# A change to a kernel

A Trainium2 kernel in Tile. Each change is traced through the code before it is run; then its result is given, and at the end why.

## The inputs

From the reference program:

~~~python
D_MODEL = 1024
BATCH = 1
SEQ = 1024
DEPTH = 1
D_PLE = 256
RWKV_WIDTH = D_MODEL // 2
HEAD_SIZE = 64
N_HEADS = RWKV_WIDTH // HEAD_SIZE
POOL_WIDTH = D_MODEL - RWKV_WIDTH
POOL_WINDOWS = (2, 4, 8, 16)
N_POOL_GROUPS = len(POOL_WINDOWS)
POOL_GROUP = POOL_WIDTH // N_POOL_GROUPS
DECAY_LORA = 64
AAA_LORA = 64
GATE_LORA = 128
RWKV_SPLITS = (RWKV_WIDTH, 2 * RWKV_WIDTH, 3 * RWKV_WIDTH, 3 * RWKV_WIDTH + DECAY_LORA, 3 * RWKV_WIDTH + DECAY_LORA + AAA_LORA)
RWKV_IN = 3 * RWKV_WIDTH + DECAY_LORA + AAA_LORA + GATE_LORA
IN_WIDTH = RWKV_IN + POOL_WIDTH
D_FF = -(-8 * D_MODEL // (3 * 256)) * 256
ALPHA = (2.0 * DEPTH) ** 0.25
BETA = (8.0 * DEPTH) ** -0.25
LN_EPS = 1e-5
GN_EPS = 1e-5 * HEAD_SIZE
kernel_name = 'hybrid_rwkv7_pool_deepnorm'
_drawn_inputs = setup_inputs
def setup_inputs(seed: int = 0) -> dict:
    key = jax.random.key(seed)
    ks = jax.random.split(key, 32)
    f32 = jnp.float32
    L, D = DEPTH, D_MODEL
    def nrm(k, shape, scale):
        return jax.random.normal(k, shape, f32) * scale
    lin = jnp.linspace(0.0, 1.0, RWKV_WIDTH, dtype=f32)
    return {
        'x': nrm(ks[0], (BATCH, SEQ, D), 1.0),
        'p': nrm(ks[1], (L, BATCH, SEQ, D_PLE), 1.0),
        'ln_in_g': 1.0 + nrm(ks[2], (D,), 0.02),
        'ln_in_b': nrm(ks[3], (D,), 0.02),
        'w_in': nrm(ks[4], (L, D, IN_WIDTH), D ** -0.5),
        'mu_shift': jax.random.uniform(ks[5], (L, RWKV_IN), f32),
        'w0': (-6.0 + 5.0 * lin ** 0.85)[None, :] + nrm(ks[6], (L, RWKV_WIDTH), 0.1),
        'wl_up': nrm(ks[7], (L, DECAY_LORA, RWKV_WIDTH), 0.1 * DECAY_LORA ** -0.5),
        'a0': nrm(ks[8], (L, RWKV_WIDTH), 0.1),
        'al_up': nrm(ks[9], (L, AAA_LORA, RWKV_WIDTH), 0.1 * AAA_LORA ** -0.5),
        'gl_up': nrm(ks[10], (L, GATE_LORA, RWKV_WIDTH), GATE_LORA ** -0.5),
        'k_k': 0.85 + nrm(ks[11], (L, RWKV_WIDTH), 0.05),
        'k_a': 1.0 + nrm(ks[12], (L, RWKV_WIDTH), 0.05),
        'r_k': nrm(ks[13], (L, N_HEADS, HEAD_SIZE), 0.1),
        'lnx_g': 1.0 + nrm(ks[14], (L, RWKV_WIDTH), 0.02),
        'lnx_b': nrm(ks[15], (L, RWKV_WIDTH), 0.02),
        'pool_w': nrm(ks[16], (L, N_POOL_GROUPS, POOL_GROUP, POOL_GROUP), POOL_GROUP ** -0.5),
        'pool_scale': 1.0 + nrm(ks[17], (L, POOL_WIDTH), 0.1),
        'w_out': nrm(ks[18], (L, D, D), BETA * D ** -0.5),
        'ln1_g': 1.0 + nrm(ks[19], (L, D), 0.02),
        'ln1_b': nrm(ks[20], (L, D), 0.02),
        'ffn_gate': nrm(ks[21], (L, D, D_FF), D ** -0.5),
        'ffn_up': nrm(ks[22], (L, D, D_FF), D ** -0.5),
        'ffn_down': nrm(ks[23], (L, D_FF, D), BETA * D_FF ** -0.5),
        'pl_proj': nrm(ks[24], (L, D_PLE, D), BETA * D_PLE ** -0.5),
        'pl_gate': nrm(ks[25], (L, D, D), D ** -0.5),
        'ln2_g': 1.0 + nrm(ks[26], (L, D), 0.02),
        'ln2_b': nrm(ks[27], (L, D), 0.02),
    }
def setup_inputs(seed=0):
    import zlib
    import numpy as np
    out = dict(_drawn_inputs(seed))
    spreads = {}
    factors = {'ln_in_b': 2.889,
     'wl_up': 8.0,
     'a0': 7.12,
     'al_up': 7.602,
     'k_k': 8.0,
     'k_a': 6.015,
     'lnx_g': 22.424,
     'lnx_b': 22.735,
     'ln1_g': 2.8,
     'ln1_b': 2.901,
     'ln2_g': 7.852,
     'ln2_b': 8.736,
     'pool_scale': 2.856}
    for name, (base, spread) in spreads.items():
        noise = np.random.default_rng([zlib.crc32(name.encode()), seed]).standard_normal(out[name].shape)
        drawn = base * np.exp(spread * noise) if base else spread * noise
        out[name] = __import__('jax').numpy.asarray(drawn.astype(out[name].dtype))
    for name, factor in factors.items():
        out[name] = (out[name] * factor).astype(out[name].dtype)
    return out
~~~

## The kernel

This version passes the check below. Parts that the changes do not touch are left out, as marked.

~~~python
import math
from contextlib import ExitStack
import concourse.bass as bass
import concourse.tile as tile
from concourse import mybir
from concourse._compat import with_exitstack
from concourse.masks import make_identity
F32 = mybir.dt.float32
F32R = mybir.dt.float32r
AF = mybir.ActivationFunctionType
ALU = mybir.AluOpType
PSUM = bass.MemoryType.PSUM
DRAM = bass.MemoryType.DRAM
AX = mybir.AxisListType
T = 1024
OUT_K = [4, 5, 6, 7, 0, 1, 2, 3]
D = 1024
KT = 8
NP = 4
CH = 64
NC = 8
NFF = 22
PLE = 256
ALPHA = 2.0 ** 0.25
LN_EPS = 1e-5
GN_EPS = 1e-5 * 64
DECAY = [7.38403150e-01, -2.23932079e-01, 3.39554149e-02, -3.43247040e-03,
         2.60245296e-04, -1.58445669e-05, 7.95516283e-07]
MU, W0, A0, KK, KA, RK, LG, LB, PS, IG, IB, MG, MB = 0, 14, 18, 22, 26, 30, 34, 38, 42, 46, 54, 62, 70
NCOL = 78
def _no(*_):
    pass
@with_exitstack
def hybrid_layer(ctx, tc, x, pT, w_in, cols, rows, lora, gl, pool_w, w_out,
                 ff_gate, ff_up, ff_down, pl_proj, pl_gate, out, dbg=_no):
    nc = tc.nc
    V, S, G, PE = nc.vector, nc.scalar, nc.gpsimd, nc.tensor
    def mm(o, l, r, a, z):
        PE.matmul(o, lhsT=l, rhs=r, start=a, stop=z)
    def mul(o, a, b):
        V.tensor_tensor(o, a, b, ALU.mult)
    cp = ctx.enter_context(tc.tile_pool(name="const", bufs=1))
    dp = ctx.enter_context(tc.tile_pool(name="scr", bufs=2, space=DRAM))
    hp = ctx.enter_context(tc.tile_pool(name="act", bufs=4))
    pa = ExitStack()
    cq = pa.enter_context(tc.tile_pool(name="const2", bufs=1))
    ident = cp.tile([128, 128], F32, name="ident")
    make_identity(nc, ident)
    bones = cq.tile([128, 128], F32, name="bones")
# ... lines 50 to 52 left out
    jm = cq.tile([128, 128], F32, name="jm")
    V.tensor_scalar(jm, bones, 1.0 / 64, None, ALU.mult)
    cmat = cq.tile([128, 128], F32, name="cmat")
    V.tensor_tensor(cmat, ident, jm, ALU.subtract)
    gmask = cq.tile([128, 128], F32, name="gmask")
    bmask = cq.tile([128, 4], F32, name="bmask")
# ... lines 59 to 70 left out
    e0 = cq.tile([128, 65 * NC + 1], F32, name="e0")
    V.memset(e0, 0.0)
    V.memset(e0[:, 0:65 * NC + 1:65], 1.0)
    cnt = cq.tile([128, 16], F32, name="cnt")
    for j in range(16):
        V.memset(cnt[:, j:j + 1], 1.0 / (j + 1))
    epsl = cp.tile([128, 1], F32, name="epsl")
    V.memset(epsl, LN_EPS)
    epsg = cq.tile([128, 1], F32, name="epsg")
    V.memset(epsg, GN_EPS)
    qb = cq.tile([128, 2], F32, name="qb")
    V.memset(qb[:, 0:1], DECAY[5])
    V.memset(qb[:, 1:2], DECAY[0])
    col = cp.tile([128, NCOL], F32, name="col")
    nc.scalar.dma_start(col, cols)
    omu = cq.tile([128, 14], F32, name="omu")
    V.tensor_scalar(omu, col[:, MU:MU + 14], -1.0, 1.0, ALU.mult, ALU.add)
    nbias = cp.tile([128, 16], F32, name="nbias")
    V.tensor_scalar(nbias[:, 0:8], col[:, IB:IB + 8], -1.0, None, ALU.mult)
    V.tensor_scalar(nbias[:, 8:16], col[:, MB:MB + 8], -1.0, None, ALU.mult)
    hw0 = cq.tile([128, 8], F32, name="hw0")
    V.tensor_scalar(hw0, col[:, W0:W0 + 8], 0.5, None, ALU.mult)
    hka = cq.tile([128, 4], F32, name="hka")
    V.tensor_scalar(hka, col[:, KA:KA + 4], 0.5, None, ALU.mult)
    oka = cq.tile([128, 4], F32, name="oka")
    V.tensor_scalar(oka, col[:, KA:KA + 4], -0.5, 1.0, ALU.mult, ALU.add)
    lor = cq.tile([128, 512], F32, name="lor")
    glw = cq.tile([128, 512], F32, name="glw")
    h_d = dp.tile([T, D], F32, name="h_d", bufs=1)
    ya_d = dp.tile([NP, 128, T], F32, name="ya_d", bufs=1)
    yb_d = dp.tile([NP, 128, T], F32, name="yb_d", bufs=1)
    e_d = dp.tile([T, D], F32, name="e_d", bufs=1)
    pe_d = dp.tile([T, D], F32, name="pe_d", bufs=1)
    m_d = dp.tile([T, D], F32, name="m_d", bufs=1)
    a_d = dp.tile([7, NFF // 2, 128, 512], F32, name="a_d", bufs=1)
    rkv_d = dp.tile([3 * NP, 128, 512], F32, name="rkv_d", bufs=1)
    st8 = cq.tile([128, NP, 64], F32, name="st8")
    mmp = ctx.enter_context(tc.tile_pool(name="mm", bufs=3, space=PSUM))
    def act_tiles(nm):
        return [hp.tile([128, KT, 512], F32R, name=f"{nm}{i}", tag="act") for i in range(4)]
    hT = act_tiles("hT")
    def stats(pool, srcs):
        n = len(srcs)
        mv = pool.tile([128, 4, 2], F32, name="mv", tag="mv", bufs=2)
        for j, src in enumerate(srcs):
            st = pool.tile([128, 2, 6], F32, name="st", tag="st", bufs=2)
            for i in range(2):
                V.bn_stats(st[:, i, :], src[:, 512 * i:512 * i + 512])
            V.bn_aggr(mv[:, j, :], st.rearrange("p a b -> p (a b)"))
        var = mv[:, 0:n, 1]
        rs = pool.tile([128, 4], F32, name="rs", tag="rs", bufs=2)[:, 0:n]
        S.activation(rs, var, AF.Abs_reciprocal_sqrt, bias=epsl)
        sd = pool.tile([128, 4], F32, name="sd", tag="sd", bufs=2)[:, 0:n]
        V.scalar_tensor_tensor(sd, var, LN_EPS, rs, ALU.add, ALU.mult)
        V.scalar_tensor_tensor(sd, sd, -0.5, rs, ALU.mult, ALU.mult)
        V.scalar_tensor_tensor(rs, sd, 1.5, rs, ALU.add, ALU.mult)
        return [mv[:, j, 0:1] for j in range(n)], [rs[:, j:j + 1] for j in range(n)]
    def center(pool, xh, on_act):
        m, rs = stats(pool, xh)
        nm = pool.tile([128, 4], F32, name="nm", tag="nm", bufs=2)
        for j, xt in enumerate(xh):
            if j not in on_act:
                V.tensor_scalar(xt, xt, m[j], rs[j], ALU.subtract, ALU.mult)
                continue
            V.scalar_tensor_tensor(nm[:, j:j + 1], m[j], -1.0, rs[j], ALU.mult, ALU.mult)
            S.activation(xt, xt, AF.Identity, bias=nm[:, j:j + 1], scale=rs[j])
    def flip(xh, hl, g, b, tmp, lo):
        for k in range(KT):
            pt = mmp.tile([128, 512], F32, name="pt", tag="mm")
            for i in range(4):
                PE.transpose(pt[:, 128 * i:128 * i + 128], xh[i][:, 128 * k:128 * k + 128], ident)
            gc, bc = col[:, g + k:g + k + 1], col[:, b + k:b + k + 1]
            h, l = hl[0][k], hl[1][k]
            S.activation(h, pt, AF.Identity, bias=bc, scale=gc)
            hb = tmp()
            nb = 0 if g == IG else 8
            S.activation(hb, h.bitcast(F32), AF.Identity, bias=nbias[:, nb + k:nb + k + 1])
            (lo[k % 2]).scalar_tensor_tensor(l, pt, gc, hb, ALU.mult, ALU.subtract)
    with pa:
        s1 = pa.enter_context(tc.tile_pool(name="a1", bufs=2))
        s2 = pa.enter_context(tc.tile_pool(name="a2", bufs=2))
        zpool = ExitStack()
        s3 = zpool.enter_context(tc.tile_pool(name="a3", bufs=2, side="right"))
        pap = pa.enter_context(tc.tile_pool(name="pa", bufs=1, space=PSUM))
        pbp = pa.enter_context(tc.tile_pool(name="pb", bufs=2, space=PSUM))
        chp = pa.enter_context(tc.tile_pool(name="chp", bufs=1, space=PSUM))
        yp = pa.enter_context(tc.tile_pool(name="yp", bufs=1, space=PSUM))
        def psa(name):
            return pap.tile([128, 512], F32, name=name, tag="pa")
        def psb(name):
            return pbp.tile([128, 512], F32, name=name, tag="pb")
        KA_BUFS = 6
        def k2(name, dt=F32, w=512):
            return s1.tile([128, w], dt, name=name, tag="k2", bufs=KA_BUFS)
        def kb(name):
            return s1.tile([128, NC, 64], F32, name=name, tag="kb", bufs=3)
        rga = s1.tile([128, D], F32, name="rga", tag="bk", bufs=2)
        rba = s1.tile([128, D], F32, name="rba", tag="bk", bufs=2)
        xs = []
        def load_x(hf):
            for i in range(4):
                tt = 4 * hf + i
                if i % 2 == 0:
                    tag, n = (("ga", 2), ("ga", 2), ("gB", 1), ("gK", 1))[2 * hf + i // 2]
                    xt2 = s2.tile([128, 2, D], F32, name=f"x{tt}", tag=tag, bufs=n)
                xt = xt2[:, i % 2, :]
                nc.sync.dma_start(xt, x[128 * tt:128 * tt + 128, :])
                xs.append(xt)
        def norm_x(hf):
            center(s1, xs[4 * hf:4 * hf + 4], ())
            flip(xs[4 * hf:4 * hf + 4], [[t[:, k, :] for k in range(KT)] for t in hT[2 * hf:2 * hf + 2]], IG, IB, lambda: k2("ht"), (V, V))
        def keep_x(hf):
            for i in range(4):
                tt = 4 * hf + i
                E = V
                E.tensor_tensor(xs[tt], xs[tt], rga, ALU.mult)
                E.tensor_tensor(xs[tt], xs[tt], rba, ALU.add)
                nc.sync.dma_start(h_d[128 * tt:128 * tt + 128, :], xs[tt])
        def z_weights(j, pre=None):
            hs, ls = [], []
            pool, th, nh, tl, nl = pre or (s3, "wh", 2, "wl", 2)
            for q in range(2):
                wr = s3.tile([128, 4, 128], F32, name="wr", tag="wr", bufs=2)
                nc.sync.dma_start(wr, w_in[j, :, 4 * q:4 * q + 4, :])
                wh = pool.tile([128, 4, 128], F32R, name="wh", tag=th, bufs=nh)
                S.copy(wh, wr)
                wl = pool.tile([128, 4, 128], F32R, name="wl", tag=tl, bufs=nl)
                V.tensor_tensor(wl, wr, wh.bitcast(F32), ALU.subtract)
                hs.append(wh)
                ls.append(wl)
            return hs, ls
        def z_part(pz, w, q, hf):
            hs, ls = w
            hh, hl = hT[2 * hf], hT[2 * hf + 1]
            for i in range(4):
                k = 4 * q + i
                mm(pz, hs[q][:, i, :], hh[:, k, :], k == 0, False)
                mm(pz, hs[q][:, i, :], hl[:, k, :], False, False)
                mm(pz, ls[q][:, i, :], hh[:, k, :], False, k == KT - 1)
        def z_mm(j):
            w = z_weights(j)
            pz = [mmp.tile([128, 512], F32, name=f"pz{hf}", tag="mm") for hf in range(2)]
            for q in range(2):
                for hf in range(2):
                    z_part(pz[hf], w, q, hf)
            return pz
        def z_shift(j, dst, pz=None):
            pz = pz or z_mm(j)
            mu, om = col[:, MU + j:MU + j + 1], omu[:, j:j + 1]
            zc = s1.tile([128, 1], F32, name="zc", tag="zc", bufs=2)
            for hf in range(2):
# ... lines 222 to 225 left out
                if hf == 0:
                    S.copy(zc, pz[hf][:, 511:512])
                else:
                    V.scalar_tensor_tensor(d[:, 0:1], zc, mu, d[:, 0:1], ALU.mult, ALU.add)
        cut = [slice(0, 512), slice(512, 1024)]
        class Proj:
            def part(self, src, cs, h, l):
                r = kb("er").rearrange("p c t -> p (c t)")
                nc.sync.dma_start(r, src[:, cs])
                S.copy(h, r)
                V.tensor_tensor(l, r, h.bitcast(F32), ALU.subtract)
                return h, l
            def tokens(self, hf):
                t = s2.tile([128, 4, 512], F32R, name="eq", tag="kt", bufs=1)
                return [self.part(pT[128 * k:128 * k + 128], cut[hf], t[:, 2 * k, :], t[:, 2 * k + 1, :]) for k in range(2)]
            def weights(self, cf):
                res = []
                for k in range(2):
                    h, l = [s1.tile([128, 512], F32R, name="ew", tag=tag, bufs=n)
                            for tag, n in (("rkv", 6), ("rkv", 6)) if cf] or                            [s1.tile([128, 512], F32R, name="ew", tag=tag, bufs=2) for tag in ("ex", "fx")]
                    res.append(self.part(pl_proj[128 * k:128 * k + 128], cut[cf], h, l))
                return res
            def out(self, q, w, hf, cf):
                for i in range(4):
                    tsl = slice(128 * i, 128 * i + 128)
                    ps = psb("pe") if i % 2 else yp.tile([128, 512], F32, name="pe", tag="py")
                    for k in range(2):
                        mm(ps, q[k][0][:, tsl], w[k][0], k == 0, False)
                        mm(ps, q[k][0][:, tsl], w[k][1], False, False)
                        mm(ps, q[k][1][:, tsl], w[k][0], False, k == 1)
                    o = s2.tile([128, 512], F32, name="eo", tag="post", bufs=2)
                    S.copy(o, ps)
                    t0 = 512 * hf + 128 * i
                    nc.sync.dma_start(pe_d[t0:t0 + 128, cut[cf]], o)
            def begin(self):
                self.q, self.w0 = self.tokens(0), self.weights(0)
                self.out(self.q, self.w0, 0, 0)
            def rest(self):
                w1 = self.weights(1)
                self.out(self.q, w1, 0, 1)
                q = self.tokens(1)
                self.out(q, w1, 1, 1)
                self.out(q, self.w0, 1, 0)
        halves = lambda t: [t[:, 0:512], t[:, 512:1024]]
        lw = s1.tile([128, T], F32, name="lw", bufs=1)
        gs = s1.tile([128, T], F32, name="gs", bufs=1)
# ... lines 272 to 278 left out
        for hf in range(2):
            norm_x(hf)
            zp.append([mmp.tile([128, 512], F32, name="pz12", tag="mm"), psb("pz13")])
# ... lines 282 to 299 left out
        HR = [slice(0, 64), slice(64, 128)]
        def front(pair, q, p, s, r, k, v):
# ... lines 302 to 323 left out
            Ep = s2.tile([128, NC, 65], F32, name="Ep", tag="ep", bufs=1)
# ... lines 325 to 329 left out
            gi = s1.tile([128, NC, 1], F32, name="gi", tag="gi", bufs=2)
            V.reciprocal(gi, Ep[:, :, 64:65])
            ge = s1.tile([128, NC, 1], F32, name="ge", tag="ge", bufs=4)
# ... lines 333 to 349 left out
            bk = s1.tile([128, NC, 128], F32, name="bk", tag="bk", bufs=2)
# ... lines 351 to 359 left out
            bv = s2.tile([128, 512], F32, name="bv", tag="bv", bufs=4)
            V.tensor_tensor(bv, pb, v, ALU.mult)
            vt = s2.tile([128, NC, 64], F32, name="vt", tag="vt", bufs=4)
# ... lines 363 to 368 left out
        def gram(pr):
            gmb = gmask[:, None, :].to_broadcast([128, 4, 128])
            gx = [s2.tile([128, 2, NC, 128], F32, name=n, tag=n, bufs=1) for n in ("gB", "gK")]
            kt2 = s2.tile([128, 2, NC, 128], F32, name="kt", tag="kt", bufs=1)
# ... lines 373 to 393 left out
        def inverse(pr):
            gB = pr["gB"]
            abf = s1.tile([128, 272], F32, name="ab", tag="ab", bufs=1)
            ab = abf[:, 0:256].rearrange("b (s t) -> b s t", t=16)
            QR = HR
            for q in range(2):
# ... lines 400 to 403 left out
                dc = s1.tile([128, NC, 16], F32, name="dc", tag="dc", bufs=2)
                V.tensor_reduce(dc, dg.rearrange("p c (q t) -> p c t q", q=4), AX.X, ALU.add)
                d1 = dp.tile([NC, 128, 16], F32, name="d1", tag="d1", bufs=4)
# ... lines 407 to 409 left out
            eff = s1.tile([128, 528], F32, name="ef", tag="ef", bufs=1)
# ... lines 411 to 416 left out
            tm = s1.tile([128, 512], F32, name="tm", tag="kb", bufs=3)
            for t in range(1, 4):
# ... lines 419 to 421 left out
                V.tensor_reduce(e4[:, :, 0:t, t:t + 1], tv, AX.X, ALU.add)
            def off(lo, n):
                mi, hi = lo + n, lo + 2 * n
                tv = tm[:, 0:n * n * n].rearrange("b (i t s) -> b i t s", t=n, s=n)
# ... lines 426 to 439 left out
            EF = []
            for q in range(2):
                d2 = dp.tile([2 * NC, 128, 16], F32, name="d2", tag="d2", bufs=4)
                nc.sync.dma_start(d2.rearrange("(x c) (a i) t -> (c a) x (i t)", x=2, i=16), ef[QR[q]])
                cc = s1.tile([128, 2 * NC, 16], F32, name="cc", tag="cc", bufs=2)
                nc.sync.dma_start(cc, d2.rearrange("g p t -> p g t"))
                E_, F_ = [s1.tile([128, NC, 64], F32, name=n, tag=n, bufs=2) for n in ("ex", "fx")]
# ... lines 447 to 451 left out
            def diag(l, rr, nm):
                ps = psb(nm)
                for c in range(NC):
                    for R in HR:
                        mm(ps[R, 64 * c:64 * c + 64], l[R, c, :], rr[R, c, :], True, True)
                return v3(ps)
# ... lines 458 to 460 left out
            for i in range(3):
                for q, (E_, n1) in enumerate(EF):
                    pz = diag(n1, rr[q], "pzz")
                    if i != 1:
                        rr[q] = kb("rr") if i == 0 else gB[:, q, :, 0:64]
                    V.tensor_tensor(rr[q], pz, E_, ALU.add)
        def chain(pr):
# ... lines 468 to 470 left out
            vt = [d["vt"] for d in tk2]
            st = [[st8[:, p, :] if s else None for p in ps_]]
            st += [[ga[:, q, c, 0:64] for q in range(2)] for c in range(NC - 1)] + [[st8[:, p, :] for p in ps_]]
            def small(nm, *parts):
                ps = chp.tile([128, 2, 64], F32, name=nm, tag="ch")
                for q in range(2):
                    for i, (l, rr) in enumerate(parts):
                        for R in HR:
                            mm(ps[R, q, :], l[q][R, :], rr[q][R, :], i == 0, i == len(parts) - 1)
                return ps
            two = lambda t, c, o: [t[:, q, c, o:o + 64] for q in range(2)]
            for c in range(NC):
                more = c + 1 < NC or s == 0
                sc = st[c]
                vc = [v[:, c, :] for v in vt]
                parts = [(two(gK, c, 0), vc)]
                if sc[0] is not None:
                    parts.append((two(ga, c, 0), sc))
                ws = s2.tile([128, 2, 64], F32, name="ws", tag="ws", bufs=2)
                V.tensor_copy(ws, small("cw", *parts))
                if more and sc[0] is not None:
                    sg = s2.tile([128, 2, 64], F32, name="sge", tag="sge", bufs=2)
                    for q in range(2):
                        S.activation(sg[:, q, :], sc[q], AF.Copy, scale=tk2[q]["ge"][:, c, :])
                pu = small("cu", (two(gB, c, 0), [ws[:, q, :] for q in range(2)]))
                V.tensor_copy(gB[:, :, c, 0:64], pu)
                if more:
                    pn = small("cs", (two(kt, c, 64), vc), (two(kt, c, 0), two(gB, c, 0)))
                    for q in range(2):
                        if sc[0] is None:
                            V.tensor_scalar(st[c + 1][q], pn[:, q, :], tk2[q]["ge"][:, c, :], None, ALU.mult)
                        else:
                            V.scalar_tensor_tensor(st[c + 1][q], pn[:, q, :], tk2[q]["ge"][:, c, :], sg[:, q, :],
                                                   ALU.mult, ALU.add)
            for q, d in enumerate(tk2):
                py = yp.tile([128, 512], F32, name="py", tag="py") if q == 0 else psb("py")
                for c in range(NC):
                    parts = [(vt[q][:, c, :], gK[:, q, c, 64:128]), (gB[:, q, c, 0:64], gB[:, q, c, 64:128])]
                    if st[c][q] is not None:
                        parts.append((st[c][q], ga[:, q, c, 64:128]))
                    for i, (l, rr) in enumerate(parts):
                        for R in HR:
                            mm(py[R, 64 * c:64 * c + 64], l[R, :], rr[R, :], i == 0, i == len(parts) - 1)
                post(d, py)
        def post(d, py):
            p, s = d["p"], d["s"]
            pt = lambda n: s2.tile([128, 512], F32, name=n, tag="post", bufs=2)
            ys = pt("ys")
            S.activation(ys, py, AF.Square)
            pvv = chp.tile([128, 512], F32, name="pvv", tag="ch")
            mm(pvv, jm, ys, True, True)
            y0 = pt("y0")
            S.activation(y0, pvv, AF.Abs_reciprocal_sqrt, bias=epsg)
            V.scalar_tensor_tensor(ys, pvv, GN_EPS, y0, ALU.add, ALU.mult)
            V.scalar_tensor_tensor(ys, ys, -0.5, y0, ALU.mult, ALU.mult)
# ... lines 526 to 528 left out
            pg = chp.tile([128, 512], F32, name="pgate", tag="ch")
            mm(pg, glw[:, 128 * p:128 * p + 128], gs[:, 512 * s:512 * s + 512], True, True)
            V.scalar_tensor_tensor(ys, ys, col[:, LB + p:LB + p + 1], pg, ALU.add, ALU.mult)
            nc.sync.dma_start(ya_d[p, :, 512 * s:512 * s + 512], ys)
            dbg(f"ya{p}{s}", ys)
        def rkv(b, p, s):
            return s1.tile([128, 512], F32, name="rkv"[b] + f"{p}{s}", tag="rkv", bufs=6)
        def z_pair(p):
            res = []
            for b in range(3):
                t = [rkv(b, p, 0), s3.tile([128, 512], F32, name="rkv"[b] + f"{p}1", tag="pg", bufs=5)]
                z_shift(4 * b + p, t)
                nc.sync.dma_start(rkv_d[3 * p + b], t[1])
                res.append(t[0])
            return res
        def z_again(p):
            res = []
            for b in range(3):
                t = rkv(b, p, 1)
                nc.sync.dma_start(t, rkv_d[3 * p + b])
                res.append(t)
            return res
        def pool_group(g):
            W = 2 << g
            def pk2(n, w=512):
                return s3.tile([128, w], F32, name=n, tag="pg", bufs=5)
            pz = z_mm(14 + g)
            res = []
            plw = s3.tile([128, 128], F32, name="plw", tag="plw", bufs=1)
            nc.sync.dma_start(plw, pool_w[:, g, :])
            uh = []
            for hf in range(2):
                u = pk2("u", w=528)
                if hf == 0:
                    G.memset(u[:, 0:16], 0.0)
                else:
                    G.tensor_copy(u[:, 0:16], uh[0][:, 512:528])
                S.copy(u[:, 16:528], pz[hf])
                uh.append(u)
            for hf in range(2):
                u = uh[hf]
                a = pk2("wsa", w=528)
                b = pk2("wsb", w=528) if W > 2 else None
                ex = W - 2
                V.tensor_tensor(a[:, 16 - ex:528], u[:, 16 - ex:528], u[:, 15 - ex:527], ALU.add)
# ... lines 574 to 580 left out
                dd = a[:, 16:528]
                n = W - 1 if hf == 0 else 0
                V.scalar_tensor_tensor(dd[:, n:], dd[:, n:], 1.0 / W, us[:, n:], ALU.mult, ALU.subtract)
                if n:
                    V.tensor_tensor(dd[:, 0:n], dd[:, 0:n], cnt[:, 0:n], ALU.mult)
                    V.tensor_tensor(dd[:, 0:n], dd[:, 0:n], us[:, 0:n], ALU.subtract)
                res.append(dd)
            return plw, res
        def pool_out(g, plw, res):
            for hf, dd in enumerate(res):
                py = mmp.tile([128, 512], F32, name="pp", tag="mm")
                mm(py, plw, dd, True, True)
                S.activation(dd, py, AF.Copy, scale=col[:, PS + g:PS + g + 1])
                nc.sync.dma_start(yb_d[g, :, 512 * hf:512 * hf + 512], dd)
                dbg(f"yb{g}{hf}", dd)
        tk = []
        def fr(t):
            s, p = divmod(t, 4)
            if t % 2 == 0:
                tk.append(dict(t=[], ga=s2.tile([128, 2, NC, 128], F32, name="ga", tag="ga", bufs=2)))
            v = z_pair(p) if s == 0 else z_again(p)
            if t < 2:
                keep_x(t)
            front(tk[-1], t % 2, p, s, *v)
        def solve(pr):
            with tc.high_priority():
                gram(pr)
                inverse(pr)
                chain(pr)
# ... lines 610 to 617 left out
        for g in (2, 1, 0):
            pools.append(pool_group(g))
            pool_out(g + 1, *pools[-2])
        pool_out(0, *pools[-1])
        zpool.close()
        ostk = ExitStack()
        s4 = ostk.enter_context(tc.tile_pool(name="a4", bufs=2, side="right"))
        wo = act_tiles("wo")
        def wo_part(i, cf):
            return [wo[i // 2][:, 4 * (i % 2) + 2 * x + cf, :] for x in range(2)]
        def out_weights():
            for i in range(8):
                k = OUT_K[i]
                for cf in range(2):
                    h, l = wo_part(i, cf)
                    r = s4.tile([128, 512], F32, name="wr4", tag="o", bufs=2)
                    nc.sync.dma_start(r, w_out[128 * k:128 * k + 128, 512 * cf:512 * cf + 512])
                    S.copy(h, r)
                    V.tensor_tensor(l, r, h.bitcast(F32), ALU.subtract)
        def mix(tt):
            tsl = slice(128 * tt, 128 * tt + 128)
            n = 8 if tt < 4 else 6
            yh, yl = [], []
            for g in range(2):
                m = (4, n - 4)[g]
                yr = s4.tile([128, 4, 128], F32, name="mr", tag="mr", bufs=1)[:, 0:m, :]
                h = s4.tile([128, 4, 128], F32R, name="mh", tag="mh", bufs=4)[:, 0:m, :]
                l = s4.tile([128, 4, 128], F32R, name="ml", tag="ml", bufs=4)[:, 0:m, :]
                nc.sync.dma_start(yr, (yb_d, ya_d)[g][0:m, :, tsl].rearrange("k p t -> p k t"))
                S.copy(h, yr)
                V.tensor_tensor(l, yr, h.bitcast(F32), ALU.subtract)
                yh += [h[:, i, :] for i in range(m)]
                yl += [l[:, i, :] for i in range(m)]
            for cf in range(2):
                cs = slice(512 * cf, 512 * cf + 512)
                o = s4.tile([128, 512], F32, name="o", tag="o", bufs=2)
                nc.sync.dma_start(o, h_d[tsl, cs])
                ps = mmp.tile([128, 512], F32, name="pm", tag="mm")
                for i in range(n):
                    wh, wl = wo_part(i, cf)
                    mm(ps, yh[i], wh, i == 0, False)
                    mm(ps, yh[i], wl, False, False)
                    mm(ps, yl[i], wh, False, i == n - 1)
                V.tensor_tensor(o, ps, o, ALU.add)
                nc.sync.dma_start(m_d[tsl, cs], o)
        out_weights()
        for tt in range(4):
            mix(tt)
    sp = ctx.enter_context(tc.tile_pool(name="b", bufs=2, reuse_waits="tile"))
    dnp = ctx.enter_context(tc.tile_pool(name="dnb", bufs=5, space=PSUM, reuse_waits="tile"))
    acc = [sp.tile([128, D], F32, name=f"acc{tt}", tag="acc", bufs=8) for tt in range(8)]
    def load_acc(tt):
        nc.sync.dma_start(acc[tt], m_d[128 * tt:128 * tt + 128, :])
    for tt in range(4):
        load_acc(tt)
    center(sp, acc[0:4], range(4))
    for tt in range(4, 8):
        mix(tt)
    ostk.close()
    bstk = ExitStack()
    bp = bstk.enter_context(tc.tile_pool(name="bp", bufs=1, side="right", reuse_waits="tile"))
    NB = {"raw": 6, "g": 4, "pu": 4, "w": 8, "a": 4}
    def small(tag, nm, dt=F32):
        return sp.tile([128, 512], dt, name=nm, tag=tag, bufs=NB[tag])
    def wide(tag, nm, dt=F32R):
        return sp.tile([128, 2, 512], dt, name=nm, tag=tag, bufs=NB[tag])
    def flat(t):
        return t.rearrange("p x c -> p (x c)")
    def big(nm):
        return bp.tile([128, KT, 512], F32R, name=nm, tag="big", bufs=3)
    def split(h, l, r):
        S.copy(h, r)
        V.tensor_tensor(l, r, h.bitcast(F32), ALU.subtract)
        return h, l
    def load(src, nm):
        r = small("raw", nm)
        nc.sync.dma_start(r.rearrange("p (k c) -> p k c", c=src.shape[2]) if len(src.shape) == 3 else r, src)
        return r
    def wsplit(r, nm):
        t = wide("w", nm)
        return split(t[:, 0, :], t[:, 1, :], r)
    b12, b11, b21, b22 = act_tiles("h1")
    h1b = [[b11, b21], [b12, b22]]
    h1p = [[[h1b[hf][k // 4][:, 4 * x + k % 4, :] for k in range(KT)] for x in range(2)]
           for hf in range(2)]
    def norm(hf):
        flip(acc[4 * hf:4 * hf + 4], h1p[hf], MG, MB, lambda: small("raw", "ht1"), (V, V))
    def brow(i, nm, tag):
        t = flat(wide(tag, nm, F32))
        nc.sync.dma_start(t, rows[i:i + 1, :].to_broadcast([128, D]))
        return t
    norm(0)
    for tt in range(4, 8):
        load_acc(tt)
    def gate_weights(cf, n):
        wg = []
        t = big("wgb") if cf else None
        for k in range(KT):
            r = load(pl_gate[128 * k:128 * k + 128, 512 * cf:512 * cf + 512], "wgr")
            if k < n:
                wg.append(wsplit(r, "wg"))
            elif cf and k >= 4:
                wg.append(split(t[:, 2 * k - 8, :], t[:, 2 * k - 7, :], r))
            else:
                wg.append(split(small("g", "wgh", F32R), small("pu", "wgl", F32R), r))
        return wg
    wg0 = gate_weights(0, 4)
    t23 = big("w23")
    w23 = []
    for i, k in enumerate((2, 3)):
        hl = [t23[:, 4 * i + 2 * x:4 * i + 2 * x + 2, :].rearrange("p c f -> p (c f)") for x in range(2)]
        for cf in range(2):
            r = load(w_out[128 * k:128 * k + 128, 512 * cf:512 * cf + 512], "w23r")
            split(hl[0][:, 512 * cf:512 * cf + 512], hl[1][:, 512 * cf:512 * cf + 512], r)
        w23.append(hl)
    yh, yl = flat(wide("a", "y23h")), flat(wide("a", "y23l"))
    for i in range(2):
        r = load(ya_d[2 + i, :, 512:1024], "y23")
        split(yh[:, 512 * i:512 * i + 512], yl[:, 512 * i:512 * i + 512], r)
    for tt in range(4, 8):
        for cf in range(2):
            cs = slice(512 * cf, 512 * cf + 512)
            ps = mmp.tile([128, 512], F32, name="pm", tag="mm")
            for i, (wh, wl) in enumerate(w23):
                tsl = slice(512 * i + 128 * tt - 512, 512 * i + 128 * tt - 384)
                mm(ps, yh[:, tsl], wh[:, cs], i == 0, False)
                mm(ps, yh[:, tsl], wl[:, cs], False, False)
                mm(ps, yl[:, tsl], wh[:, cs], False, i == 1)
            V.tensor_tensor(acc[tt][:, cs], ps, acc[tt][:, cs], ALU.add)
    wg1 = gate_weights(1, 4)
    center(sp, acc[4:8], range(4))
    norm(1)
    def embed(wg, cf, hf, also=None):
        cs = slice(512 * cf, 512 * cf + 512)
        for tt in range(4 * hf, 4 * hf + 4):
            tsl = slice(128 * tt, 128 * tt + 128)
            hsl = slice(128 * (tt % 4), 128 * (tt % 4) + 128)
            hh, hl = h1p[hf]
            pa2 = wide("a", "per", F32)
            pe, sg = pa2[:, 0, :], pa2[:, 1, :]
            nc.sync.dma_start(pe, pe_d[tsl, cs])
            ps = dnp.tile([128, 512], F32, name="pgt", tag="dn")
            for k in range(KT):
                wh, wl = wg[k]
                mm(ps, hh[k][:, hsl], wh, k == 0, False)
                mm(ps, hh[k][:, hsl], wl, False, False)
                mm(ps, hl[k][:, hsl], wh, False, k == KT - 1)
            S.activation(sg, ps, AF.Sigmoid)
            V.tensor_tensor(sg, pe, sg, ALU.mult)
            nc.sync.dma_start(e_d[tsl, cs], sg)
            if also is not None:
                also(tt % 4)
    def parts(t, k):
        return t[:, k, :].bitcast(F32), t[:, 4 + k, :].bitcast(F32)
    def keep(t, k, r):
        split(t[:, k, :], t[:, 4 + k, :], r)
    def sums13(k):
        (h11, l11), (h12, l12), (h22, l22) = [parts(t, k) for t in (b11, b12, b22)]
        t1, t3 = [small("raw", f"t{i}") for i in range(2)]
        V.tensor_tensor(t3, h22, h12, ALU.subtract)
        V.tensor_tensor(t3, t3, l12, ALU.subtract)
        V.tensor_tensor(t3, t3, l22, ALU.add)
        keep(tb3, k, t3)
        V.tensor_tensor(t1, h12, h11, ALU.subtract)
        V.tensor_tensor(t1, t1, l11, ALU.subtract)
        V.tensor_tensor(t1, t1, l12, ALU.add)
        keep(tb1, k, t1)
    def less(k, dst, b, t):
        (hb, lb), (ht, lt) = parts(b, k), parts(t, k)
        r = small("raw", "tr")
        V.tensor_tensor(r, hb, ht, ALU.subtract)
        V.tensor_tensor(r, r, lt, ALU.subtract)
        V.tensor_tensor(r, r, lb, ALU.add)
        keep(dst, k, r)
    embed(wg0, 0, 0)
    embed(wg1, 1, 0)
    tb1, tb3 = big("tb1"), big("tb3")
    wg2 = gate_weights(0, 4)
    embed(wg1, 1, 1, sums13)
    tb2 = big("tb2")
    embed(wg2, 0, 1, lambda k: less(k, tb2, b22, tb1))
    tb4 = hp.tile([128, KT, 512], F32R, name="tb4", tag="act")
    for k in range(4):
        less(k, tb4, b21, tb2)
    def seven(src, f, ps_, evict):
        a = [[load(src[f + i, :, 4 * j:4 * j + 4, :], f"a{i}{j}") for j in range(2)] for i in range(2)]
        (a11, a12), (a21, a22) = a
        w1, w2 = wsplit(a11, "p1"), wsplit(a12, "p2")
        s3 = small("raw", "s3")
        V.tensor_tensor(s3, a11, a21, ALU.subtract)
        V.tensor_tensor(a21, a21, a22, ALU.add)
        V.tensor_tensor(a11, a21, a11, ALU.subtract)
        w6, w5 = wsplit(a11, "p6"), wsplit(a21, "p5")
        V.tensor_tensor(a12, a12, a11, ALU.subtract)
        w7, w3, w4 = wsplit(s3, "p7"), wsplit(a12, "p3"), wsplit(a22, "p4")
        def prod(w, b, nm):
            ps = ps_(nm)
            for k in range(4):
                ks = slice(128 * k, 128 * k + 128)
                mm(ps, w[0][:, ks], b[:, k, :], k == 0, False)
                mm(ps, w[0][:, ks], b[:, 4 + k, :], False, False)
                mm(ps, w[1][:, ks], b[:, k, :], False, k == 3)
            return ps
        def add(ps, u, t):
            V.tensor_tensor(t, ps, u, ALU.add)
            return t
# ... lines 824 to 833 left out
    def gate_up(n, mid):
        f = 2 * n
        g = {}
        def keep_gate(i, t, ps, u, c):
            d = g[i, t] = small("g", "gs")
            V.tensor_tensor(d, ps, u, ALU.add)
            S.activation(d, d, AF.Silu)
        def save(i, t):
            nc.sync.dma_start(a_d[i, n], t)
        def keep_up(i, t, ps, u, c):
            d = g[i, t]
            c = small("pu", "c") if c is None else c
            V.tensor_tensor(c, ps, u, ALU.add)
            V.tensor_tensor(d, c, d, ALU.mult)
            if (i, t) != (0, 1):
                save({(0, 0): 0, (1, 0): 1, (1, 1): 3}[i, t], d)
        seven(ff_gate, f, lambda nm: mmp.tile([128, 512], F32, name=nm, tag="mm"), keep_gate)
        mid()
        seven(ff_up, f, lambda nm: dnp.tile([128, 512], F32, name=nm, tag="dn"), keep_up)
# ... lines 853 to 863 left out
    def fin(tt):
        a = acc[tt]
        (m,), (rs,) = stats(sp, [a])
        V.scalar_tensor_tensor(a, a, m, grows[0], ALU.subtract, ALU.mult)
        V.scalar_tensor_tensor(a, a, rs, grows[1], ALU.mult, ALU.add)
        nc.sync.dma_start(out[128 * tt:128 * tt + 128, :], a)
# ... lines 870 to 872 left out
        for cf in range(2):
# ... lines 874 to 884 left out
    NK = NFF // 2
    bstk.close()
    bq = ctx.enter_context(tc.tile_pool(name="bq", bufs=1, side="right", reuse_waits="tile"))
    px = [mmp.tile([128, 512], F32, name="px", tag="mm") for i in range(3)]
    px.append(dnp.tile([128, 512], F32, name="px", tag="dn"))
    py = [dnp.tile([128, 512], F32, name="py", tag="dn") for i in range(4)]
    t4 = bq.tile([128, NK, 512], F32, name="t4", tag="t4", bufs=1)
    def parts_of_two():
        while True:
            for _ in range(8):
                yield wide("w", "dw")
            for _ in range(4):
                t = hp.tile([128, KT, 512], F32R, name="da", tag="act")
                for i in range(4):
                    yield t[:, 2 * i:2 * i + 2, :]
            for _ in range(6):
                yield bq.tile([128, 2, 512], F32R, name="db", tag="db", bufs=6)
    room = parts_of_two()
    def two(r):
        t = next(room)
        return split(t[:, 0, :], t[:, 1, :], r)
    def a_two(i, k):
        return two(load(a_d[i, k], "ar"))
    def w_raw(j, c, k):
        f = 2 * k + j
        return load(ff_down[128 * f:128 * f + 128, 512 * c:512 * c + 512], "wdr")
    def step(ps, a, w, first, last, only=range(4)):
        for i in only:
            tsl = slice(128 * i, 128 * i + 128)
            mm(ps[i], a[0][:, tsl], w[0], first, False)
            mm(ps[i], a[0][:, tsl], w[1], False, False)
            mm(ps[i], a[1][:, tsl], w[0], False, last)
    def into(hf, cf, i, t):
        d = acc[4 * hf + i][:, 512 * cf:512 * cf + 512]
        V.tensor_tensor(d, t, d, ALU.add)
    def all_into(hf, cf, ps):
        for i in range(4):
            into(hf, cf, i, ps[i])
    us, p5 = [], []
    def up_to(ps):
        for i in range(4):
            V.tensor_tensor(us[i], ps[i], us[i], ALU.add)
# ... lines 927 to 972 left out
_SHAPES = [
# ... lines 974 to 1003 left out
def kernel(**inputs):
    import concourse.bacc as bacc
    from concourse.bass_utils import run_bass_kernel_spmd
    arrays = pack(inputs)
    nc = bacc.Bacc("TRN2", target_bir_lowering=False, num_devices=1, dynamic_dma_scratch_size=1024)
    args = [nc.dram_tensor(n, s, F32, kind="ExternalInput").ap() for n, s in _SHAPES]
    out = nc.dram_tensor("out", (T, D), F32, kind="ExternalOutput").ap()
    with tile.TileContext(nc) as tc:
        hybrid_layer(tc, *args, out)
    r = run_bass_kernel_spmd(nc, [arrays], core_ids=[0])
    return r.results[0]["out"][None]
~~~

## The check

Each version is built for the chip and then run in the instruction-level simulator with its race detector on. The run must end, and the outputs must be finite and agree with the reference within bounds. A version can fail by a data race, a semaphore race, a deadlock, NaN or inf, wrong values, a read of memory that it has not written, or a refusal by the build. The simulator fills memory that was never written with NaN and refuses most reads of bytes that still belong to an earlier tile. Tile gives a tile its slot at its first write; tiles of one tag take their slots in the order in which the code first writes them, while other ready work may be reordered; a deadlock over slots is found when the kernel is built.

## Change 1, to the kernel above

~~~diff
--- before.py
+++ after.py
@@ -109,14 +109,17 @@
     def act_tiles(nm):
         return [hp.tile([128, KT, 512], F32R, name=f"{nm}{i}", tag="act") for i in range(4)]
     hT = act_tiles("hT")
-    def stats(pool, srcs):
+    st1 = cp.tile([128, 2, 6], F32, name="st1")
+    mv1 = cp.tile([128, 4, 2], F32, name="mv1")
+    def stats(pool, srcs, mv=None):
         n = len(srcs)
-        mv = pool.tile([128, 4, 2], F32, name="mv", tag="mv", bufs=2)
-        for j, src in enumerate(srcs):
-            st = pool.tile([128, 2, 6], F32, name="st", tag="st", bufs=2)
-            for i in range(2):
-                V.bn_stats(st[:, i, :], src[:, 512 * i:512 * i + 512])
-            V.bn_aggr(mv[:, j, :], st.rearrange("p a b -> p (a b)"))
+        if mv is None:
+            mv = pool.tile([128, 4, 2], F32, name="mv", tag="mv", bufs=2)
+            for j, src in enumerate(srcs):
+                st = pool.tile([128, 2, 6], F32, name="st", tag="st", bufs=2)
+                for i in range(2):
+                    V.bn_stats(st[:, i, :], src[:, 512 * i:512 * i + 512])
+                V.bn_aggr(mv[:, j, :], st.rearrange("p a b -> p (a b)"))
         var = mv[:, 0:n, 1]
         rs = pool.tile([128, 4], F32, name="rs", tag="rs", bufs=2)[:, 0:n]
         S.activation(rs, var, AF.Abs_reciprocal_sqrt, bias=epsl)
@@ -125,8 +128,8 @@
         V.scalar_tensor_tensor(sd, sd, -0.5, rs, ALU.mult, ALU.mult)
         V.scalar_tensor_tensor(rs, sd, 1.5, rs, ALU.add, ALU.mult)
         return [mv[:, j, 0:1] for j in range(n)], [rs[:, j:j + 1] for j in range(n)]
-    def center(pool, xh, on_act):
-        m, rs = stats(pool, xh)
+    def center(pool, xh, on_act, mv=None):
+        m, rs = stats(pool, xh, mv)
         nm = pool.tile([128, 4], F32, name="nm", tag="nm", bufs=2)
         for j, xt in enumerate(xh):
             if j not in on_act:
@@ -134,7 +137,7 @@
                 continue
             V.scalar_tensor_tensor(nm[:, j:j + 1], m[j], -1.0, rs[j], ALU.mult, ALU.mult)
             S.activation(xt, xt, AF.Identity, bias=nm[:, j:j + 1], scale=rs[j])
-    def flip(xh, hl, g, b, tmp, lo):
+    def flip(xh, hl, g, b, tmp, lo, shift=None, mid=None):
         for k in range(KT):
             pt = mmp.tile([128, 512], F32, name="pt", tag="mm")
             for i in range(4):
@@ -144,8 +147,13 @@
             S.activation(h, pt, AF.Identity, bias=bc, scale=gc)
             hb = tmp()
             nb = 0 if g == IG else 8
-            S.activation(hb, h.bitcast(F32), AF.Identity, bias=nbias[:, nb + k:nb + k + 1])
+            if shift is None:
+                S.activation(hb, h.bitcast(F32), AF.Identity, bias=nbias[:, nb + k:nb + k + 1])
+            else:
+                shift.tensor_scalar(hb, h.bitcast(F32), bc, None, ALU.subtract)
             (lo[k % 2]).scalar_tensor_tensor(l, pt, gc, hb, ALU.mult, ALU.subtract)
+            if mid:
+                mid(k)
     with pa:
         s1 = pa.enter_context(tc.tile_pool(name="a1", bufs=2))
         s2 = pa.enter_context(tc.tile_pool(name="a2", bufs=2))
@@ -554,7 +562,7 @@
                 return s3.tile([128, w], F32, name=n, tag="pg", bufs=5)
             pz = z_mm(14 + g)
             res = []
-            plw = s3.tile([128, 128], F32, name="plw", tag="plw", bufs=1)
+            plw = s3.tile([128, 128], F32, name="plw", tag="plw", bufs=2)
             nc.sync.dma_start(plw, pool_w[:, g, :])
             uh = []
             for hf in range(2):
@@ -648,10 +656,13 @@
                 V.tensor_tensor(l, yr, h.bitcast(F32), ALU.subtract)
                 yh += [h[:, i, :] for i in range(m)]
                 yl += [l[:, i, :] for i in range(m)]
-            for cf in range(2):
+            def part(cf):
                 cs = slice(512 * cf, 512 * cf + 512)
-                o = s4.tile([128, 512], F32, name="o", tag="o", bufs=2)
-                nc.sync.dma_start(o, h_d[tsl, cs])
+                if tt < 4:
+                    o = s4.tile([128, 512], F32, name="o", tag="o", bufs=2)
+                    nc.sync.dma_start(o, h_d[tsl, cs])
+                else:
+                    o = acc[tt][:, cs]
                 ps = mmp.tile([128, 512], F32, name="pm", tag="mm")
                 for i in range(n):
                     wh, wl = wo_part(i, cf)
@@ -659,7 +670,15 @@
                     mm(ps, yh[i], wl, False, False)
                     mm(ps, yl[i], wh, False, i == n - 1)
                 V.tensor_tensor(o, ps, o, ALU.add)
-                nc.sync.dma_start(m_d[tsl, cs], o)
+                if tt < 4:
+                    nc.sync.dma_start(m_d[tsl, cs], o)
+                    V.bn_stats(st1[:, cf, :], o)
+            if tt >= 6:
+                return yh, yl
+            for cf in range(2):
+                part(cf)
+            if tt < 4:
+                V.bn_aggr(mv1[:, tt, :], st1.rearrange("p a b -> p (a b)"))
         out_weights()
         for tt in range(4):
             mix(tt)
@@ -668,14 +687,27 @@
     acc = [sp.tile([128, D], F32, name=f"acc{tt}", tag="acc", bufs=8) for tt in range(8)]
     def load_acc(tt):
         nc.sync.dma_start(acc[tt], m_d[128 * tt:128 * tt + 128, :])
+    for tt in range(4, 8):
+        nc.sync.dma_start(acc[tt], h_d[128 * tt:128 * tt + 128, :])
     for tt in range(4):
         load_acc(tt)
-    center(sp, acc[0:4], range(4))
-    for tt in range(4, 8):
+    center(sp, acc[0:4], range(4), mv1)
+    for tt in (4, 5):
         mix(tt)
-    ostk.close()
-    bstk = ExitStack()
-    bp = bstk.enter_context(tc.tile_pool(name="bp", bufs=1, side="right", reuse_waits="tile"))
+    rest = {}
+    for tt in (6, 7):
+        yh, yl = mix(tt)
+        for cf in range(2):
+            rest[tt, cf] = yh, yl, dnp.tile([128, 512], F32, name="pm", tag="dn")
+    def row_part(tt, cf, idx, first, last):
+        yh, yl, ps = rest[tt, cf]
+        for n, i in enumerate(idx):
+            wh, wl = wo_part(i, cf)
+            mm(ps, yh[i], wh, first and n == 0, False)
+            mm(ps, yh[i], wl, False, False)
+            mm(ps, yl[i], wh, False, last and n == len(idx) - 1)
+    for tt, cf in rest:
+        row_part(tt, cf, (4, 5), True, False)
     NB = {"raw": 6, "g": 4, "pu": 4, "w": 8, "a": 4}
     def small(tag, nm, dt=F32):
         return sp.tile([128, 512], dt, name=nm, tag=tag, bufs=NB[tag])
@@ -696,19 +728,31 @@
     def wsplit(r, nm):
         t = wide("w", nm)
         return split(t[:, 0, :], t[:, 1, :], r)
-    b12, b11, b21, b22 = act_tiles("h1")
+    b12, b22, b21, b11 = act_tiles("h1")
     h1b = [[b11, b21], [b12, b22]]
     h1p = [[[h1b[hf][k // 4][:, 4 * x + k % 4, :] for k in range(KT)] for x in range(2)]
            for hf in range(2)]
-    def norm(hf):
-        flip(acc[4 * hf:4 * hf + 4], h1p[hf], MG, MB, lambda: small("raw", "ht1"), (V, V))
+    def norm(hf, mid=None):
+        flip(acc[4 * hf:4 * hf + 4], h1p[hf], MG, MB, lambda: small("raw", "ht1"), (V, V), None, mid)
     def brow(i, nm, tag):
         t = flat(wide(tag, nm, F32))
         nc.sync.dma_start(t, rows[i:i + 1, :].to_broadcast([128, D]))
         return t
-    norm(0)
-    for tt in range(4, 8):
-        load_acc(tt)
+    def gate_half(k):
+        r = load(pl_gate[128 * k:128 * k + 128, 0:512], "wgr")
+        return wsplit(r, "wg") if k < 4 else split(small("g", "wgh", F32R), small("pu", "wgl", F32R), r)
+    wg0 = []
+    def between(k):
+        if k % 2:
+            tt, cf = 6 + k // 4, k // 2 % 2
+            row_part(tt, cf, range(4), False, True)
+            a = acc[tt][:, 512 * cf:512 * cf + 512]
+            V.tensor_tensor(a, rest[tt, cf][2], a, ALU.add)
+        wg0.append(gate_half(k))
+    norm(0, between)
+    ostk.close()
+    bstk = ExitStack()
+    bp = bstk.enter_context(tc.tile_pool(name="bp", bufs=1, side="right", reuse_waits="tile"))
     def gate_weights(cf, n):
         wg = []
         t = big("wgb") if cf else None
@@ -721,7 +765,6 @@
             else:
                 wg.append(split(small("g", "wgh", F32R), small("pu", "wgl", F32R), r))
         return wg
-    wg0 = gate_weights(0, 4)
     t23 = big("w23")
     w23 = []
     for i, k in enumerate((2, 3)):
~~~

### Trace

1. The hunks, in order.
 - `stats`/`center` gain `mv`; `st1` and `mv1` join the `cp` pool.
 - `flip` gains `shift` and `mid`.
 - `plw` goes from `bufs=1` to `bufs=2` in `s3`.
 - `mix` gets `part(cf)`. Rows tt<4 go through tag `o`, `m_d` and `st1`. Rows tt≥4 add in place into `acc[tt]`. Rows tt≥6 return their operands early.
 - `acc[4..7]` load from `h_d`. `rest` holds four `dn` PSUM tiles, and `row_part` opens their groups.
 - `act_tiles("h1")` is unpacked in another order. `between` runs inside `norm(0)`. `ostk.close()` and the opening of `bp` move after it. `load_acc(4..7)` and the old `wg0` line go.

2. Statistics. In `mix(0)` the V queue does `V.tensor_tensor(o, ps, o, ALU.add)`, then `V.bn_stats(st1[:, cf, :], o)` for cf 0 and 1, then `V.bn_aggr(mv1[:, tt, :], ...)`. These are the 512-wide halves the old loop took from `acc`, which is a copy of `m_d`. Calls tt 0..3 fill all four rows of `mv1`, and `var = mv[:, 0:n, 1]` reads n=4 rows. Is the single `st1` overwritten too early? `mix(1)` writes it after `mix(0)`'s aggregation read it, and Tile tracks that write-after-read. `center(s1, ...)`, `center(sp, acc[4:8], ...)` and `fin` pass no `mv` and take the old branch.

3. `flip`: no caller passes `shift`, so the `S.activation(hb, ...)` line still runs; `mid` is only set by `norm(0, between)`.

4. Space at phase A, printed tiles only, in bytes per partition, rounded to 32.
 - `cp`: 512+32+320+64 = 928, plus 96 new.
 - `hp`: 65536. `cq`: about 9600.
 - `s1`: 12288+6144+8192+64+12288+8192+8192+192+1088+1024+2112+2048+384 = 62208.
 - `s2`: 16384+24576+4096+2080+16384+2048 = 65568.
 - `s3`: 12288+10560+1024 = 23872.
 The sum is 227808. If only 1024 bytes of scratch come off 229376, the limit is 228352, leaving 544. Left-out lines may add tags, so the total cannot be closed; the growth is 608 bytes. This stays a residual build risk without a printed line showing an overflow.

5. Space at phase B: `hp` 65536, `sp` 32768+12288+8192+8192+32768+16384+384 = 110976, `bp` 49152, `cp` 1024 make 226688, under the same limit by 1664. While `s4` is open instead of `bp` it takes 4096+2048+8192+8192 = 22528, which is less. `sp` and `s4` now overlap for longer, but both pools were open together before as well.

6. Rows 4 and 5. Who writes `acc[4]` before the add? `nc.sync.dma_start(acc[tt], h_d[...])` loads the full 1024 columns, and `keep_x(0)` and `keep_x(1)` wrote all eight row blocks of `h_d`. Then `o = acc[tt][:, cs]` and `V.tensor_tensor(o, ps, o, ALU.add)`: one PSUM input, one SBUF input, legal on VectorE. The result is h plus six terms, what `m_d` held. Nothing still loads `m_d` rows 4..7, since that `load_acc` loop is removed.

7. Rows 6 and 7. `mix(6)` returns six `yh`/`yl` slices: i 0..3 from `yb_d`, 4..5 from `ya_d`. `mh` and `ml` have `bufs=4`; two tiles for tt=6 and two for tt=7 fill them, and those of 4 and 5 are released once their matmuls end. None is requested afterwards, so holding them to the end of `norm(0)` blocks nothing.

8. Accumulation groups. First trip: `row_part(6, 0, (4, 5), True, False)` starts at i=4 only. Later `row_part(..., range(4), False, True)` starts nowhere and stops at i=3. Could a transpose or another group clear the bits in between? The Trainium skill says a `first_mm` clears its 2 KiB bank on the written quadrants. Each `dn` tile is a whole bank, four of five slots are used, and `pt`/`pm` sit in `mmp`; the 3+5 banks are disjoint. `between` at k=1,3,5,7 gives (6,0),(6,1),(7,0),(7,1): each group closes once and is added to its own half of `acc`. Terms i 0..5 each enter once; k=2,3 of `w_out` follow in the w23 loop, as before.

9. The sharp question: `norm(0)` writes h1 tiles while `wo` is still read. Does tag `act` (four slots) deadlock? `wo_part(i)` uses `wo[i // 2]`. `wo[3]` (i 6,7) is last read in `mix(3)`. `wo[2]` (i 4,5) is last read by the four `row_part(tt, cf, (4, 5), ...)` calls before `norm(0)`. `wo[0]` and `wo[1]` live until k=7. `flip` k=0..3 writes `b11`, k=4..7 writes `b21`: just two tiles, for two freed slots. `b12` and `b22` are first written in `norm(1)`, after `between(7)`. Slots go out at first write from those free, so `b11` and `b21` fit. Matching by declaration index also works, since the new unpacking puts `b21` third and `b11` fourth, at `wo[2]` and `wo[3]`.

10. Other tags inside `between`. `raw` (6) alternates `ht1` and `wgr`, each consumed in its own trip. `wg0` takes four of eight `w` slots, four `g` and four `pu`, as `gate_weights(0, 4)` did; `gate_weights(1, 4)` takes the other four `w` and a `big`. List order k=0..7 is kept for `embed`. `pt` has three slots, each freed by its own k's activation and subtraction, which wait on nothing later.

11. The moved close. `bp` opens after `between(7)`, so its first tile `t23` may cover `mh`/`ml` bytes; Tile orders its write behind their release. `big` refers to `bp` but is first called after that. `gate_half` calls only `load`, `wsplit`, `small` and `split`, all defined earlier.

12. `embed` reuses `dn` after the VectorE adds read the four tiles. `center(sp, acc[4:8])` follows the w23 adds on the same tiles, so it sees the final sums.

13. Weighing: no fault appears in the printed lines. The riskiest access is writing `b11`/`b21` while `wo[0]` and `wo[1]` are live, closed by `row_part(tt, cf, (4, 5), True, False)` being the last use of `wo[2]` ahead of `norm(0, between)`. The remaining doubt is the 608 bytes in phase A. The forecast is a pass.

Verdict before the run: it passes the check (chance of passing: 81 in 100).

### Result

The version passed the check. It also gave the right result on a Trainium2 chip.

## Why change 1 passed

A near version deadlocked:

~~~text
DeadlockException: Deadlock detected!
Tile h12_6058 (needed by I-6161, InstActivation from kernel.py::147) is waiting for a slot of tag 'act' of pool 'act' (bufs=4); all of that tag's slots are held by h11_6057, wo0_5524, wo1_5525, wo2_5526.
Tile pt_6221 (needed by I-6222, InstMatmult from kernel.py::144) is waiting for a slot of tag 'mm' of pool 'mm' (bufs=3); all of that tag's slots are held by pt_6156, pt_6171, pt_6206.
If the tiles on a line above must be live at the same time, raise bufs= for their tag or give some of them another tag.
  line 1038, in kernel: with tile.TileContext(nc) as tc:
~~~

From that version to this one:

~~~diff
--- before.py
+++ after.py
@@ -675,5 +675,5 @@
                     V.bn_stats(st1[:, cf, :], o)
             if tt >= 6:
-                return part
+                return yh, yl
             for cf in range(2):
                 part(cf)
@@ -695,5 +695,18 @@
     for tt in (4, 5):
         mix(tt)
-    late_rows = [mix(tt) for tt in (6, 7)]
+    rest = {}
+    for tt in (6, 7):
+        yh, yl = mix(tt)
+        for cf in range(2):
+            rest[tt, cf] = yh, yl, dnp.tile([128, 512], F32, name="pm", tag="dn")
+    def row_part(tt, cf, idx, first, last):
+        yh, yl, ps = rest[tt, cf]
+        for n, i in enumerate(idx):
+            wh, wl = wo_part(i, cf)
+            mm(ps, yh[i], wh, first and n == 0, False)
+            mm(ps, yh[i], wl, False, False)
+            mm(ps, yl[i], wh, False, last and n == len(idx) - 1)
+    for tt, cf in rest:
+        row_part(tt, cf, (4, 5), True, False)
     NB = {"raw": 6, "g": 4, "pu": 4, "w": 8, "a": 4}
     def small(tag, nm, dt=F32):
@@ -716,5 +729,5 @@
         t = wide("w", nm)
         return split(t[:, 0, :], t[:, 1, :], r)
-    b12, b11, b21, b22 = act_tiles("h1")
+    b12, b22, b21, b11 = act_tiles("h1")
     h1b = [[b11, b21], [b12, b22]]
     h1p = [[[h1b[hf][k // 4][:, 4 * x + k % 4, :] for k in range(KT)] for x in range(2)]
@@ -732,5 +745,8 @@
     def between(k):
         if k % 2:
-            late_rows[k // 4](k // 2 % 2)
+            tt, cf = 6 + k // 4, k // 2 % 2
+            row_part(tt, cf, range(4), False, True)
+            a = acc[tt][:, 512 * cf:512 * cf + 512]
+            V.tensor_tensor(a, rest[tt, cf][2], a, ALU.add)
         wg0.append(gate_half(k))
     norm(0, between)
~~~

The riskiest place is tag `act`: four slots, with `b11` and `b21` first written inside `norm(0, between)` while `wo` tiles are still read. `wo[3]` is last read in `mix(3)`, so `b11` has a slot. `b21`, first written by `flip` at k=4, needs a second one. `row_part(tt, cf, (4, 5), True, False)`, run four times before `norm(0, between)`, holds the last reads of `wo[2]`. `between` then reads only `range(4)`, that is `wo[0]` and `wo[1]`.

The near version shows what that prevents. Its `late_rows[k // 4](k // 2 % 2)` ran the whole sum i=0..5 inside `between`, so `wo2` stayed live until k=7. The message says so: h12 (there `b21`) waits for a slot held by "h11_6057, wo0_5524, wo1_5525, wo2_5526". The k=4 activation waits on reads issued up to k=7, and those come after it in code order. The `pt_6221` line closes the ring: the held `pt` tiles of k=4, 5 and 6 wait for activations into that same h12, and the `pm` tile of k=7, which `part` took from tag `mm`, is first written only after `pt_6221`, so the last reads of `wo2` cannot run ahead.

Deciding rule: a slot is given at first write, for tiles of one tag in code order, and freed only after the old tile's last use, read or write. It comes from the check's text and the message. Whether the new unpacking order matters is not run separately.

The trace in hindsight. Step 9 decided it: it placed the last reads of `wo[3]` and `wo[2]` ahead of `norm(0)`, and counted two new tiles for two freed slots. The byte sums of steps 4 and 5 recount to 227808 and 226688, and the growth to 608. Step 4 could not be closed because of left-out lines and used an assumed scratch deduction; the pass settles that the build finds room. Step 9's remark that "Matching by declaration index also works" was a side guess that the result does not test. Step 8's split accumulation groups are borne out by the simulator, and the chip result was right too.

To carry over. When work that reads old tiles is moved in between first writes of new tiles of the same tag, list for each new tile which old tile's last read comes before it in code order, and count the slots freed by then.
